# A change to a kernel

A Trainium2 kernel in Tile for eight cores. Each change is traced through the code before it is run; then its result is given, and at the end why.

## The inputs

From the reference program:

~~~python
D_MODEL = 1024
BATCH = 1
SEQ = 256
DEPTH = 2
DEC_BATCH = 1
DEC_SEQ = 512
PAST_LEN = 128
GRID_W = 64
HEAD_DIM = 64
AXIAL_DIM = HEAD_DIM // 2
GQA_HEADS = 8
GQA_KV_HEADS = 2
GQA_GROUP = GQA_HEADS // GQA_KV_HEADS
DIFF_HEADS = 4
DIFF_V_DIM = 2 * HEAD_DIM
GQA_Q = GQA_HEADS * HEAD_DIM
GQA_KV = GQA_KV_HEADS * HEAD_DIM
DIFF_QK = DIFF_HEADS * 2 * HEAD_DIM
DIFF_V = DIFF_HEADS * DIFF_V_DIM
MIX_WIDTH = GQA_Q + DIFF_V
IN_WIDTH = GQA_Q + 2 * GQA_KV + 2 * DIFF_QK + DIFF_V
SPLITS = (GQA_Q, GQA_Q + GQA_KV, GQA_Q + 2 * GQA_KV, GQA_Q + 2 * GQA_KV + DIFF_QK, GQA_Q + 2 * GQA_KV + 2 * DIFF_QK)
D_FF = ((8 * D_MODEL + 3 * 256 - 1) // (3 * 256)) * 256
ROPE_THETA = 10000.0
Q_BLOCK = 128
NORM_EPS = 1e-6
DIFF_NORM_EPS = 1e-5
kernel_name = "hybrid_gqa_axial_diffattn_encoder"
_drawn_inputs = setup_float32
def setup_float32(seed: int = 0) -> dict:
    key = jax.random.key(0)
    ks = jax.random.split(key, 18)
    f32 = jnp.float32
    def gain(k, shape):
        return 1.0 + 0.02 * jax.random.normal(k, shape, f32)
    return {
        "x_prompt": jax.random.normal(ks[0], (BATCH, SEQ, D_MODEL), f32),
        "x_sample": jax.random.normal(ks[1], (DEC_BATCH, DEC_SEQ, D_MODEL), f32),
        "w_in": jax.random.normal(ks[2], (DEPTH, D_MODEL, IN_WIDTH), f32) * D_MODEL ** -0.5,
        "w_out": jax.random.normal(ks[3], (DEPTH, MIX_WIDTH, D_MODEL), f32) * MIX_WIDTH ** -0.5,
        "attn_norm": gain(ks[4], (DEPTH, D_MODEL)),
        "gqa_q_norm": gain(ks[5], (DEPTH, HEAD_DIM)),
        "gqa_k_norm": gain(ks[6], (DEPTH, HEAD_DIM)),
        "diff_lambda_q1": 0.1 * jax.random.normal(ks[7], (DEPTH, HEAD_DIM), f32),
        "diff_lambda_k1": 0.1 * jax.random.normal(ks[8], (DEPTH, HEAD_DIM), f32),
        "diff_lambda_q2": 0.1 * jax.random.normal(ks[9], (DEPTH, HEAD_DIM), f32),
        "diff_lambda_k2": 0.1 * jax.random.normal(ks[10], (DEPTH, HEAD_DIM), f32),
        "diff_sub_norm": gain(ks[11], (DEPTH, DIFF_V_DIM)),
        "ffn_norm": gain(ks[12], (DEPTH, D_MODEL)),
        "w_gate_up": jax.random.normal(ks[13], (DEPTH, D_MODEL, 2 * D_FF), f32) * D_MODEL ** -0.5,
        "w_down": jax.random.normal(ks[14], (DEPTH, D_FF, D_MODEL), f32) * D_FF ** -0.5,
        "final_norm": gain(ks[15], (D_MODEL,)),
    }
def setup_float32(seed=0):
    import zlib
    import numpy as np
    out = dict(_drawn_inputs(seed))
    spreads = {}
    factors = {'gqa_q_norm': 8.0,
     'gqa_k_norm': 8.0,
     'diff_lambda_q2': 4.136,
     'diff_sub_norm': 3.656,
     'ffn_norm': 3.2,
     'final_norm': 2.842}
    for name, (base, spread) in spreads.items():
        noise = np.random.default_rng([zlib.crc32(name.encode()), seed]).standard_normal(out[name].shape)
        drawn = base * np.exp(spread * noise) if base else spread * noise
        out[name] = __import__('jax').numpy.asarray(drawn.astype(out[name].dtype))
    for name, factor in factors.items():
        out[name] = (out[name] * factor).astype(out[name].dtype)
    return out
def setup_inputs():
    return {k: jnp.asarray(v).astype(jnp.bfloat16) for k, v in setup_float32(0).items()}
~~~

## The kernel

This version passes the check below. Lines that stand in the diff are not repeated here, as marked.

~~~python
import math
import numpy as np
from concourse import mybir
import concourse.bass as bass
BF = mybir.dt.bfloat16
FH = mybir.dt.float16
F32 = mybir.dt.float32
AF = mybir.ActivationFunctionType
OP = mybir.AluOpType
AX = mybir.AxisListType
ET = mybir.EngineType
G8 = [list(range(8))]
D = 1024
FF = 352
KS = (128, 128, 96)
NT = (32, 64)
EXPSET = "natural_log_exp_and_others"
def input_shard_spec():
    c = ("core_a", "core_b", "hbm")
    return {
        "x_prompt": (None, c, None),
        "x_sample": (None, c, None),
        "w_down": (None, c, None),
    }
def _angles(pos, dim):
    inv = 10000.0 ** (-np.arange(0, dim, 2, dtype=np.float64) / dim)
    a = pos.astype(np.float64)[:, None] * inv[None, :]
    return np.cos(a), np.sin(a)
def _tables():
    out = np.zeros((128, 2, 768), np.float32)
    for o, n in ((0, 512), (512, 256)):
        t = np.arange(n)
        rc, rs = _angles(t // 64, 32)
        cc, cs = _angles(t % 64, 32)
        tc, ts = _angles(t, 64)
        out[0:64, 0, o:o + n] = np.concatenate([rc, rc, cc, cc], 1).T
        out[0:64, 1, o:o + n] = np.concatenate([-rs, rs, -cs, cs], 1).T
        out[64:128, 0, o:o + n] = np.concatenate([tc, tc], 1).T
        out[64:128, 1, o:o + n] = np.concatenate([-ts, ts], 1).T
    return out.astype(np.float16)
def _mats():
    m = np.zeros((128, 3, 128), np.float16)
    m[:, 0] = np.eye(128)
    for d in range(64):
        m[d, 1, d ^ 16] = 1
        m[64 + d, 1, 64 + (d ^ 32)] = 1
    m[0:64, 2, 0:64] = 1
    return m
def kernel(tc, ins, outs):
    nc = tc.nc
    tab_d = nc.inline_tensor(_tables(), name="rope_tab")
    mat_d = nc.inline_tensor(_mats(), name="mat_tab")
    V, S, P, T = nc.vector, nc.scalar, nc.gpsimd, nc.tensor
    with tc.sbuf_pool(name="cst", bufs=1) as cst, tc.sbuf_pool(name="rcv", bufs=1) as rcv, \
            tc.sbuf_pool(name="act", bufs=1) as act, tc.psum_pool(name="ps", bufs=1) as pp:
        B = [pp.tile([128, 512], F32, name=f"B{i}") for i in range(8)]
        RX = {}
        for s in range(2):
            n = NT[s]
            RX["h", s] = rcv.tile([128, 8, 8, n], FH, name=f"rx_h{s}")
            RX["od", s] = rcv.tile([128, 8, n], FH, name=f"rx_od{s}")
            RX["og", s] = rcv.tile([128, 4, n], FH, name=f"rx_og{s}")
            for hf in range(2):
                RX["y", s, hf] = rcv.tile([128, 8, 4, n], BF, name=f"rx_y{s}{hf}")
        RX["out"] = rcv.tile([96, 8, D], BF, name="rx_out")
        with tc.collective(replica_groups=G8, shared_outs=[t[:] for t in RX.values()], sems=34) as cc, \
                tc.manual_schedule(engines={ET.PE, ET.Activation, ET.DVE, ET.Pool, ET.SP}):
            sem_at = [0]
            def send(dst, src, pattern, kind="rearrange", **kw):
                sem = cc.sems[sem_at[0]]
                sem_at[0] += 1
                inc = cc.remote_dma_broadcast_einops(dst, src, remote_sem=sem, sizes=kw or None, **{kind: pattern})
# ... lines 73 to 93 stand in the diff
            w_g = [cst.tile([128, 8, FF], BF, name=f"w_g{l}") for l in range(2)]
            w_u = [cst.tile([128, 8, FF], BF, name=f"w_u{l}") for l in range(2)]
            w_d = [cst.tile([128, 3, D], BF, name=f"w_d{l}") for l in range(2)]
            kv = (pid & 4) * 16
            dv_ = (pid & 6) * 64
            def ld_win(l, on=None):
                r = ins["w_in"][l].rearrange("(k p) f -> p k f", p=128)
                for i, (dst, off, w) in enumerate((
                        (w_qk[l][:, :, 0:64], pid * 64, 64), (w_qk[l][:, :, 64:128], pid * 64 + 768, 64),
                        (w_qk[l][:, :, 128:192], kv + 512, 64), (w_qk[l][:, :, 192:256], pid * 64 + 1280, 64),
                        (w_v[l][:, :, 0:64], kv + 640, 64), (w_v[l][:, :, 64:192], dv_ + 1792, 128))):
                    i_ = nc.sync.dma_start(out=dst, in_=r[:, :, bass.ds(off, w)])
                    if i == 0 and on is not None:
                        gate(i_, on)
            def ld_gu(l, on=None):
                for o, w in ((0, w_g), (2816, w_u)):
                    i = nc.sync.dma_start(out=w[l][:], in_=ins["w_gate_up"][l, :, bass.ds(pid * FF + o, FF)].rearrange("(k p) f -> p k f", p=128))
                    if o == 0 and on is not None:
                        gate(i, on)
            def ld_wout(l, on):
                i = nc.sync.dma_start(out=w_out[1][:], in_=ins["w_out"][l, 512:1024, :].rearrange("(k p) f -> p k f", p=128))
                gate(i, on)
                for r in range(8):
                    nc.sync.dma_start(out=w_out[0][r * 16:(r + 1) * 16, :, :],
                                      in_=ins["w_out"][l, r * 64:r * 64 + 64, :].rearrange("(a b) f -> b a f", b=16))
            def ld_wd(l):
# ... lines 120 to 138 stand in the diff
            V.memset(eps5[:], 1e-5)
            epsr = cst.tile([128, 1], F32, name="epsr")
            V.memset(epsr[:], 1.0)
            V.memset(epsr[0:64, :], 1e-6)
            one1 = cst.tile([128, 1], F32, name="one1")
            V.memset(one1[:], 1.0)
# ... lines 145 to 150 stand in the diff
                n = NT[s]
                x = xT[s]
                sq = act.tile([128, 8, n], BF, name=f"nsq{s}")
                S.activation(sq[:], x[:] if src is None else src, AF.Square)
                xg = scr[4 + s][:, 0:8 * n].rearrange("p (k l) -> p k l", k=8)
                V.tensor_tensor(xg, x[:] if src is None else src, gT[:, g0:g0 + 8].unsqueeze(2).to_broadcast([128, 8, n]), OP.mult)
                if src is not None:
                    V.tensor_copy(x[:], src)
                yield
                for k in range(8):
                    T.matmul(bank[:, 0:n], ones[:], sq[:, k, :], start=(k == 0), stop=(k == 7))
                rr = act.tile([128, n], F32, name=f"nr{s}")
                S.activation(rr[:], bank[:, 0:n], AF.Ln, bias=eps6[:], scale=1.0 / D)
                S.activation(rr[:], rr[:], AF.Exp, scale=-0.5)
                h = act.tile([128, 8, n], FH, name=f"nh{s}")
                rb = rr[:].unsqueeze(1).to_broadcast([128, 8, n])
                if final:
                    V.tensor_tensor(h[:], xg, rb, OP.mult)
                    yield
                    tp = bank[:].bitcast(FH).rearrange("p (k f) -> p k f", k=8)
                    yo = act.tile([96, D], BF, name="yo")
                    p0 = 0 if s else 64
                    for k in range(8):
                        T.transpose(tp[0:n, k, :], h[:, k, :], idf)
                    for i in range(2):
                        d = yo[p0:p0 + n, i * 512:(i + 1) * 512]
                        src_ = tp[0:n, i * 4:i * 4 + 4, :].rearrange("p k f -> p (k f)")
                        if i:
                            V.tensor_copy(d, src_)
                        else:
                            S.activation(d, src_, AF.Copy)
                    yield
                    Y = RX["out"][p0:p0 + n]
                    send(Y, yo[p0:p0 + n, :], "R p f -> S p R f", kind="repeat")
                    nc.sync.dma_start(out=outs[s][0].rearrange("(r p) f -> p r f", p=n), in_=Y)
                else:
                    for hf in range(2):
                        ks = slice(hf * 4, hf * 4 + 4)
                        V.tensor_tensor(h[:, ks], xg[:, ks], rr[:].unsqueeze(1).to_broadcast([128, 4, n]), OP.mult)
                        send(RX["h", s][:, ks], h[:, ks], "R p k l -> S p k R l", kind="repeat")
                yield
            def drain(g):
# ... lines 193 to 212 stand in the diff
            V.tensor_copy(g4[:], g4p)
# ... lines 214 to 219 stand in the diff
            for l in range(2):
                for i in range(2):
                    for qk in range(2):
                        g = gc[:, i, 2 * qk + l:2 * qk + l + 1]
                        V.tensor_scalar(TB[l][:, i, qk, :], base[:, i, 0:512], g, None, OP.mult)
                        V.tensor_scalar(TB[l][:, i, 2, qk * 256:qk * 256 + 256], base[:, i, 512:768], g, None, OP.mult)
            lp = cst.tile([128, 2, 2, 64], F32, name="lp")
            V.tensor_tensor(lp[:, 0], lamv[:, 0], lamv[:, 1], OP.mult)
            V.tensor_tensor(lp[:, 1], lamv[:, 2], lamv[:, 3], OP.mult)
            ls = cst.tile([128, 2, 2], F32, name="ls")
            V.tensor_reduce(ls[:], lp[:], AX.X, OP.add)
            le = cst.tile([128, 2, 2], F32, name="le")
            S.activation(le[:], ls[:], AF.Exp)
            nlam = cst.tile([128, 2], F32, name="nlam")
            gsub = cst.tile([128, 2], F32, name="gsub")
            for l in range(2):
                li = 0.8 - 0.6 * math.exp(-0.3 * l)
# ... lines 237 to 244 stand in the diff
                    S.activation(raw[:], ps[:], AF.Copy)
                else:
                    V.tensor_copy(raw[:], ps[:])
                S.activation(sq[:], ps[:], AF.Square)
                yield
                T.matmul(rotb[:], perm, raw[:], start=True, stop=True)
                T.matmul(ssb[:], blk[:], sq[:], start=True, stop=True)
                yield
                t1 = act.tile([128, 512], FH, name=f"t1{b}")
                t2 = act.tile([128, 512], FH, name=f"t2{b}")
                rs = act.tile([128, 512], FH, name=f"rs{b}")
                ln = scr[b]
                P.tensor_tensor(t1[:], raw[:], TB[l][:, 0, ci, :], OP.mult)
                S.activation(ln[:], ssb[:], AF.Ln, bias=epsr[:], scale=1.0 / 64)
                V.tensor_tensor(t2[:], rotb[:], TB[l][:, 1, ci, :], OP.mult)
# ... lines 260 to 266 stand in the diff
                for k in range(8):
                    i = T.matmul(bank, w_qk[l][:, k, which * 128:which * 128 + 128],
                                 RX["h", s][:, k].rearrange("p r l -> p (r l)"), start=(k == 0), stop=(k == 7))
                return i
            def v_proj(l, s, j, bank):
                for jj in range(2):
                    for k in range(8):
                        T.matmul(bank[:, jj * 192:jj * 192 + 192],
                                 RX["h", s][:, k].rearrange("p r l -> p (r l)")[:, (j + jj) * 128:(j + jj) * 128 + 128],
                                 w_v[l][:, k, :], start=(k == 0), stop=(k == 7))
            def v_evac(s, j, bank, on_act):
                j0 = j + (0 if s else 4)
                src = bank[:, 0:384].rearrange("p (j f) -> p j f", j=2)
                if on_act:
# ... lines 281 to 296 stand in the diff
                    u = t - 1
# ... lines 298 to 308 stand in the diff
                        S.activation(pT[:, 0:nk], tb[:, 0:nk], AF.Exp)
                        st[u] = pT
                    u = t - 2
                    if 0 <= u < n:
# ... lines 313 to 319 stand in the diff
                            T.matmul(pv, st[u][:, j * 128:j * 128 + 128], Vs[:, j0 + j, vc], start=(j == 0), stop=(j == nj - 1))
                        sc, oc = (128, 0) if kind else (0, 1)
# ... lines 322 to 328 stand in the diff
                        s, kind, i = tiles[u]
# ... lines 330 to 346 stand in the diff
                dv = RX["od", s][:].rearrange("p (h s) l -> p h s l", s=2)
                oc = act.tile([128, 4, n], FH, name=f"oc{s}")
                V.scalar_tensor_tensor(oc[:], dv[:, :, 1, :], nlam[:, l:l + 1], dv[:, :, 0, :], OP.mult, OP.add)
                osq = act.tile([128, 4, n], BF, name=f"osq{s}")
                S.activation(osq[:], oc[:], AF.Square)
                yield
                T.matmul(bank[:, 0:4 * n], ones[:], osq[:], start=True, stop=True)
                yield
                rd = act.tile([128, 4, n], F32, name=f"rd{s}")
                S.activation(rd[:], bank[:, 0:4 * n], AF.Ln, bias=eps5[:], scale=1.0 / 128)
                S.activation(rd[:], rd[:], AF.Exp, scale=-0.5)
                o_ = act.tile([128, 4, n], FH, name=f"on{s}")
                V.scalar_tensor_tensor(o_[:], oc[:], gsub[:, l:l + 1], rd[:], OP.mult, OP.mult)
                on[s] = o_
                yield
            def wout(l, s, bank):
                n = NT[s]
                wb = bank[:, 0:8 * n].rearrange("p (c l) -> p c l", c=8)
                for c in range(8):
                    for k in range(8):
                        kk = (k + 4) % 8
                        rhs = RX["og", s][:, kk, :] if kk < 4 else on[s][:, kk - 4, :]
                        T.matmul(wb[:, c, :], w_out[kk // 4][:, kk % 4, c * 128:(c + 1) * 128], rhs, start=(k == 0), stop=(k == 7))
                V.tensor_tensor(xT[s][:], xT[s][:], wb, OP.add)
            aT = act.tile([128, 3, 768], BF, name="aT")
            def swiglu(s, m, gp, up):
                n, N = KS[m], 8 * NT[s]
# ... lines 374 to 396 stand in the diff
                for i, w in enumerate((w_g[l], w_u[l])):
                    for k in range(8):
                        T.matmul(bank[0:n, i * 256:i * 256 + 256], w[:, k, m * 128:m * 128 + n],
                                 H[:, k].rearrange("p r l -> p (r l)"), start=(k == 0), stop=(k == 7))
                swiglu(0, m, bank[0:n, 0:256], bank[0:n, 256:512])
            def down(l, s, banks):
# ... lines 403 to 452 stand in the diff
                next(rB)
                next(rB)
                v_evac(1, 0, bk(2), True)
                v_proj(l, 1, 2, bk(3))
                v_evac(1, 2, bk(3), True)
                g = qk_proj(l, 0, 0, bk(0)[:, 0:256])
                if l == 0:
                    ld_wout(0, g)
# ... lines 461 to 503 stand in the diff
~~~

## The check

Each version is built for the chip and then run in the instruction-level simulator with its race detector on. The run must end, and the outputs must be finite and agree with the reference within bounds. A version can fail by a data race, a semaphore race, a deadlock, NaN or inf, wrong values, a read of memory that it has not written, or a refusal by the build. The simulator fills memory that was never written with NaN and refuses most reads of bytes that still belong to an earlier tile. Tile gives a tile its slot at its first write; tiles of one tag take their slots in the order in which the code first writes them, while other ready work may be reordered; a deadlock over slots is found when the kernel is built.

## Change 1, to the kernel above

~~~diff
--- before.py
+++ after.py
@@ -73,21 +73,29 @@
                 cc.wait_inc(sem, inc, acquire=[dst])
             def gate(inst, on):
                 tc.add_manual_dep(inst.ins, on.ins.name, mybir.DependencyInfo(mybir.DependencyClass.Sync, mybir.DependencyReason.DATA), reason="pace")
-            pid = nc.sync.partition_id()
             x_tok = [cst.tile([n, D], BF, name=f"x_tok{n}") for n in NT]
             nc.sync.dma_start(out=x_tok[1][:], in_=ins["x_sample"][0])
-            nc.sync.dma_start(out=x_tok[0][:], in_=ins["x_prompt"][0])
+            nc.scalar.dma_start(out=x_tok[0][:], in_=ins["x_prompt"][0])
+            S.preload_act_table_set(EXPSET)
+            pid = nc.sync.partition_id()
+            ones = cst.tile([128, 128], BF, name="ones")
+            V.memset(ones[:], 1.0)
+            hot = cst.tile([128, 512], BF, name="hot")
+            V.memset(hot[:], 0.0)
+            def warm(n, bank):
+                for _ in range(n):
+                    T.matmul(bank[:], ones[:], hot[:], start=True, stop=True)
             mats = cst.tile([128, 3, 128], FH, name="mats")
-            nc.scalar.dma_start(out=mats[:], in_=mat_d[:, :, :])
+            nc.gpsimd.dma_start(out=mats[:], in_=mat_d[:, :, :])
             gv = cst.tile([42, 128], BF, name="gv")
-            nc.scalar.dma_start(out=gv[0:16, :], in_=ins["attn_norm"][:, :].rearrange("l (k p) -> (l k) p", p=128))
-            nc.scalar.dma_start(out=gv[16:32, :], in_=ins["ffn_norm"][:, :].rearrange("l (k p) -> (l k) p", p=128))
-            nc.scalar.dma_start(out=gv[32:40, :], in_=ins["final_norm"][:].rearrange("(k p) -> k p", p=128))
-            nc.scalar.dma_start(out=gv[40:42, :], in_=ins["diff_sub_norm"][:, :])
+            nc.gpsimd.dma_start(out=gv[0:16, :], in_=ins["attn_norm"][:, :].rearrange("l (k p) -> (l k) p", p=128))
+            nc.gpsimd.dma_start(out=gv[16:32, :], in_=ins["ffn_norm"][:, :].rearrange("l (k p) -> (l k) p", p=128))
+            nc.gpsimd.dma_start(out=gv[32:40, :], in_=ins["final_norm"][:].rearrange("(k p) -> k p", p=128))
+            nc.gpsimd.dma_start(out=gv[40:42, :], in_=ins["diff_sub_norm"][:, :])
             gv2 = cst.tile([4, 128], BF, name="gv2")
             V.memset(gv2[:], 1.0)
-            nc.scalar.dma_start(out=gv2[0:2, 0:64], in_=ins["gqa_q_norm"][:, :])
-            nc.scalar.dma_start(out=gv2[2:4, 0:64], in_=ins["gqa_k_norm"][:, :])
+            nc.gpsimd.dma_start(out=gv2[0:2, 0:64], in_=ins["gqa_q_norm"][:, :])
+            nc.gpsimd.dma_start(out=gv2[2:4, 0:64], in_=ins["gqa_k_norm"][:, :])
             w_qk = [cst.tile([128, 8, 256], BF, name=f"w_qk{l}") for l in range(2)]
             w_v = [cst.tile([128, 8, 192], BF, name=f"w_v{l}") for l in range(2)]
             w_out = [cst.tile([128, 4, D], BF, name=f"w_out{i}") for i in range(2)]
@@ -120,19 +128,11 @@
                 nc.sync.dma_start(out=w_d[l][:, 0:2, :], in_=ins["w_down"][l, 0:256, :].rearrange("(k p) f -> p k f", p=128))
                 nc.sync.dma_start(out=w_d[l][0:96, 2, :], in_=ins["w_down"][l, 256:352, :])
             ld_win(0)
-            base = cst.tile([128, 2, 768], FH, name="base")
-            nc.sync.dma_start(out=base[:], in_=tab_d[:, :, :])
-            lamv = cst.tile([128, 4, 2, 64], BF, name="lamv")
-            for i, nm in enumerate(("diff_lambda_q1", "diff_lambda_k1", "diff_lambda_q2", "diff_lambda_k2")):
-                nc.scalar.dma_start(out=lamv[:, i], in_=ins[nm][:, :].unsqueeze(0).to_broadcast([128, 2, 64]))
-            S.preload_act_table_set(EXPSET)
             idf, perm = mats[:, 0, :], mats[:, 1, :]
             idb = cst.tile([128, 128], BF, name="idb")
             V.tensor_copy(idb[:], idf)
             blk = cst.tile([128, 128], BF, name="blk")
             V.tensor_copy(blk[:], mats[:, 2, :])
-            ones = cst.tile([128, 128], BF, name="ones")
-            V.memset(ones[:], 1.0)
             eps6 = cst.tile([128, 1], F32, name="eps6")
             V.memset(eps6[:], 1e-6)
             eps5 = cst.tile([128, 1], F32, name="eps5")
@@ -145,6 +145,15 @@
             Vs = cst.tile([128, 6, 194], FH, name="Vs")
             V.memset(Vs[:, :, 0:1], 1.0)
             V.memset(Vs[:, :, 193:194], 1.0)
+            Qt = {s: cst.tile([128, 8 * NT[s]], FH, name=f"Qt{s}") for s in range(2)}
+            Kt = {}
+            for s in range(2):
+                for kind in range(2):
+                    Kt[s, kind] = cst.tile([128, 8 * NT[s]], FH, name=f"Kt{s}{kind}")
+                    z = slice(0, 64) if kind else slice(64, 128)
+                    V.memset(Kt[s, kind][z, :], 0.0)
+            for i in range(3):
+                V.memset(act.tile([128, 128], FH, name=f"ot{i}")[:], 0.0)
             xT = [cst.tile([128, 8, n], F32, name=f"xT{n}") for n in NT]
             scr = [act.tile([128, 512], F32, name=f"scr{i}") for i in range(6)]
             def norm(s, g0, bank, final=False, src=None):
@@ -193,20 +202,26 @@
                 for _ in g:
                     pass
             gps = B[1][:].bitcast(BF)[:, 0:42]
+            warm(9, B[7])
             T.transpose(gps, gv[:], idb[0:42, 0:42])
             gT = cst.tile([128, 42], F32, name="gT")
             V.tensor_copy(gT[:], gps)
             xps = {}
+            n1 = {}
             for s in (1, 0):
                 n = NT[s]
                 xps[s] = B[2 if s else 3][:].bitcast(BF)[:, 0:8 * n].rearrange("p (k l) -> p k l", k=8)
                 for k in range(8):
                     T.transpose(xps[s][:, k, :], x_tok[s][:, k * 128:(k + 1) * 128], idb[0:n, 0:n])
-            n1 = [norm(s, 0, B[4 + s], src=xps[s]) for s in range(2)]
-            next(n1[1])
-            next(n1[1])
-            next(n1[0])
-            next(n1[0])
+                n1[s] = norm(s, 0, B[4 + s], src=xps[s])
+                next(n1[s])
+                next(n1[s])
+                warm(2, B[7])
+            base = cst.tile([128, 2, 768], FH, name="base")
+            nc.sync.dma_start(out=base[:], in_=tab_d[:, :, :])
+            lamv = cst.tile([128, 4, 2, 64], BF, name="lamv")
+            for i, nm in enumerate(("diff_lambda_q1", "diff_lambda_k1", "diff_lambda_q2", "diff_lambda_k2")):
+                nc.sync.dma_start(out=lamv[:, i], in_=ins[nm][:, :].unsqueeze(0).to_broadcast([128, 2, 64]))
             g4p = B[1][:].bitcast(BF)[:, 64:68]
             T.transpose(g4p, gv2[:], idb[0:4, 0:4])
             g4 = cst.tile([128, 4], FH, name="g4")
@@ -214,6 +229,7 @@
             T.matmul(B[0][:, 0:4], perm, g4[:], start=True, stop=True)
             gc = cst.tile([128, 2, 4], F32, name="gc")
             V.tensor_copy(gc[:, 0], g4[:])
+            warm(8, B[7])
             V.tensor_copy(gc[:, 1], B[0][:, 0:4])
             V.tensor_scalar(gc[:, :, 0:2], gc[:, :, 0:2], 0.125, None, OP.mult)
             TB = [cst.tile([128, 2, 3, 512], FH, name=f"TB{l}") for l in range(2)]
@@ -237,8 +253,7 @@
                 V.tensor_tensor(nlam[:, l:l + 1], le[:, 1, l:l + 1], le[:, 0, l:l + 1], OP.subtract)
                 V.tensor_scalar(nlam[:, l:l + 1], nlam[:, l:l + 1], -li, None, OP.add)
                 V.tensor_scalar(gsub[:, l:l + 1], gT[:, 40 + l:41 + l], 1.0 - li, None, OP.mult)
-            QK = {1: act.tile([128, 2, 512], FH, name="QKs"), 0: act.tile([128, 2, 256], FH, name="QKp")}
-            def rope(l, ci, ps, rotb, ssb, out, b, raw_on_act):
+            def rope(l, ci, ps, rotb, ssb, outs_, b, raw_on_act):
                 raw = act.tile([128, 512], FH, name=f"raw{b}")
                 sq = act.tile([128, 512], BF, name=f"rsq{b}")
                 if raw_on_act:
@@ -260,7 +275,8 @@
                 yield
                 S.activation(rs[:], ln[:], AF.Exp, scale=-0.5)
                 V.tensor_tensor(t1[:], t1[:], t2[:], OP.add)
-                V.tensor_tensor(out, t1[:], rs[:], OP.mult)
+                for o, r, cs in outs_:
+                    V.tensor_tensor(o, t1[r, cs], rs[r, cs], OP.mult)
                 yield
             def qk_proj(l, s, which, bank):
                 n8 = 8 * NT[s]
@@ -281,16 +297,15 @@
                     S.activation(Vs[:, j0:j0 + 2, 1:193], src, AF.Copy)
                 else:
                     V.tensor_copy(Vs[:, j0:j0 + 2, 1:193], src)
-            def attention(l, R, tiles, pre):
+            def attention(l, R, tiles):
                 st = {}
                 n = len(tiles)
                 for t in range(n + 3):
                     if t < n:
                         s, kind, i = tiles[t]
                         nk = 8 * NT[s]
-                        r = slice(64, 128) if kind else slice(0, 64)
                         sb = B[R[2 + t % 2]]
-                        T.matmul(sb[:, 0:nk], QK[s][r, 0, i * 128:i * 128 + 128], QK[s][r, 1, :], start=True, stop=True)
+                        T.matmul(sb[:, 0:nk], Qt[s][:, i * 128:i * 128 + 128], Kt[s, kind][:], start=True, stop=True)
                         nm = act.tile([128, 1], FH, name=f"nm{t % 3}")
                         V.tensor_reduce(nm[:], sb[:, 0:nk], AX.X, OP.max, negate=True)
                         st[t] = nm
@@ -298,11 +313,10 @@
                     if 0 <= u < n:
                         s, kind, i = tiles[u]
                         nk = 8 * NT[s]
-                        r = slice(64, 128) if kind else slice(0, 64)
                         tb = B[R[6 + u % 2]]
                         for j in range(nk // 128):
-                            T.matmul(tb[:, j * 128:j * 128 + 128], QK[s][r, 1, j * 128:j * 128 + 128],
-                                     QK[s][r, 0, i * 128:i * 128 + 128], start=(j == 0), stop=False)
+                            T.matmul(tb[:, j * 128:j * 128 + 128], Kt[s, kind][:, j * 128:j * 128 + 128],
+                                     Qt[s][:, i * 128:i * 128 + 128], start=(j == 0), stop=False)
                         T.matmul(tb[:, 0:nk], st[u][:].to_broadcast([128, 128]),
                                  idf.unsqueeze(1).to_broadcast([128, nk // 128, 128]), start=False, stop=True)
                         pT = act.tile([128, 512], FH, name=f"pT{u % 3}")
@@ -313,7 +327,7 @@
                         s, kind, i = tiles[u]
                         nj = NT[s] // 16
                         M = 128 if kind else 64
-                        pv = B[R[1]][:, (u % 2) * 256:(u % 2) * 256 + M + 1]
+                        pv = B[R[u % 2]][:, 0:M + 1]
                         j0 = 0 if s else 4
                         vc = slice(65, 194) if kind else slice(0, 65)
                         for j in range(nj):
@@ -322,7 +336,10 @@
                         ri = act.tile([128, 1], F32, name=f"ri{u % 3}")
                         V.reciprocal(ri[:], pv[:, sc:sc + 1])
                         ot = act.tile([128, 128], FH, name=f"ot{u % 3}")
-                        V.tensor_scalar(ot[:, 0:M], pv[:, oc:oc + M], ri[:], None, OP.mult)
+                        if s:
+                            S.activation(ot[:, 0:M], pv[:, oc:oc + M], AF.Copy, scale=ri[:])
+                        else:
+                            V.tensor_scalar(ot[:, 0:M], pv[:, oc:oc + M], ri[:], None, OP.mult)
                         st[u] = ot
                     u = t - 3
                     if 0 <= u < n:
@@ -330,17 +347,16 @@
                         M = 128 if kind else 64
                         nj = NT[s] // 16
                         w = 8 * NT[s]
-                        ob = B[R[5]][:].bitcast(FH)[:, 0 if kind else 512:][0:M, 0:w]
-                        T.transpose(ob[:, i * 128:i * 128 + 128], st[u][:, 0:M], idf)
+                        ob = B[R[5]][:].bitcast(FH)[:, 0 if kind else 512:][:, 0:w]
+                        T.transpose(ob[:, i * 128:i * 128 + 128], st[u][:], idf)
                         if i == nj - 1:
                             o = act.tile([M, 8, NT[s]], FH, name=f"o{kind}{s}")
-                            S.activation(o[:].rearrange("p r l -> p (r l)"), ob, AF.Copy)
+                            V.tensor_copy(o[:].rearrange("p r l -> p (r l)"), ob[0:M])
                             if kind:
                                 send(RX["od", s][:], o[:], "R p S l -> S p R l")
                             else:
                                 send(RX["og", s][:], o[:], "R (a b) S l -> S (R b) a l", a=4, b=16)
-                    for f in pre.get(t, ()):
-                        f()
+                    yield
             on = {}
             def combine(l, s, bank):
                 n = NT[s]
@@ -374,23 +390,20 @@
                 e, p = scr[m % 2 if s else 2 + m % 2], scr[2 + m % 2 if s else m % 2]
                 e, p = e[0:n, 0:N], p[0:n, 0:N]
                 S.activation(e, gp, AF.Exp, scale=-1.0)
-                V.tensor_copy(p, up)
-                V.tensor_tensor(p, p, gp, OP.mult)
                 S.activation(e, e, AF.Ln, bias=one1[0:n, :])
                 S.activation(e, e, AF.Exp, scale=-1.0)
                 c0 = 256 if s else 0
-                V.tensor_tensor(aT[0:n, m, c0:c0 + N], e, p, OP.mult)
-            def gu_s(l, banks):
+                V.tensor_tensor(p, e, gp, OP.mult)
+                V.tensor_tensor(aT[0:n, m, c0:c0 + N], p, up, OP.mult)
+            def gu_s(l, m, gb, ub):
                 H = RX["h", 1]
-                for hf in range(2):
-                    for m in range(3):
-                        n = KS[m]
-                        for i, w in enumerate((w_g[l], w_u[l])):
-                            for k in range(hf * 4, hf * 4 + 4):
-                                T.matmul(banks[2 * m + i][0:n, :], w[:, k, m * 128:m * 128 + n],
-                                         H[:, k].rearrange("p r l -> p (r l)"), start=(k == 0), stop=(k == 7))
-                        if hf:
-                            swiglu(1, m, banks[2 * m][0:n, :], banks[2 * m + 1][0:n, :])
+                n = KS[m]
+                for w, b in ((w_g[l], gb), (w_u[l], ub)):
+                    for k in range(8):
+                        i = T.matmul(b[0:n, :], w[:, k, m * 128:m * 128 + n], H[:, k].rearrange("p r l -> p (r l)"),
+                                     start=(k == 0), stop=(k == 7))
+                swiglu(1, m, gb[0:n, :], ub[0:n, :])
+                return i
             def gu_p(l, m, bank):
                 n = KS[m]
                 H = RX["h", 0]
@@ -403,50 +416,61 @@
                 N = 8 * NT[s]
                 c0 = 256 if s else 0
                 per = 1 if s else 2
+                def mm(o, m):
+                    q = (o % per) * 256
+                    T.matmul(banks[o // per][:, q:q + N], w_d[l][0:KS[m], m, o * 128:o * 128 + 128], aT[0:KS[m], m, c0:c0 + N],
+                             start=(m == 0), stop=(m == 2))
+                first = range(0, 4 * per, per)
+                for o in first:
+                    for m in range(2):
+                        mm(o, m)
                 for hf in range(2):
                     ys = act.tile([128, 8, 4, NT[s]], BF, name=f"ys{s}{hf}")
                     for o in range(hf * 4, hf * 4 + 4):
-                        bk = banks[o // per]
-                        q = (o % per) * 256
-                        for m in range(3):
-                            n = KS[m]
-                            T.matmul(bk[:, q:q + N], w_d[l][0:n, m, o * 128:o * 128 + 128], aT[0:n, m, c0:c0 + N],
-                                     start=(m == 0), stop=(m == 2))
-                        dst = ys[:, :, o % 4, :]
-                        src = bk[:, q:q + N].rearrange("p (r l) -> p r l", r=8)
-                        if o % 2:
-                            S.activation(dst, src, AF.Copy)
-                        else:
-                            V.tensor_copy(dst, src)
+                        for m in range(2 if o in first else 0, 3):
+                            mm(o, m)
+                        if o % per == per - 1:
+                            c = o % 4 - per + 1
+                            dst = ys[:, :, c:c + per, :]
+                            src = banks[o // per][:].rearrange("p (c r l) -> p r c l", c=per, r=8)
+                            if (o // per) % 2:
+                                S.activation(dst, src, AF.Copy)
+                            else:
+                                V.tensor_copy(dst, src)
                     send(RX["y", s, hf][:], ys[:], "R p S c l -> S p R c l")
                     yield
-            def rs_sum(s, bank):
+            def rs_sum(s, banks):
                 n = NT[s]
                 for hf in range(2):
-                    sv = bank[:, hf * 4 * n:(hf + 1) * 4 * n]
+                    sv = banks[hf][:, 0:4 * n]
                     for r in range(8):
                         T.matmul(sv, idb[:], RX["y", s, hf][:, r].rearrange("p c l -> p (c l)"), start=(r == 0), stop=(r == 7))
                     xs = xT[s][:, hf * 4:hf * 4 + 4, :]
                     V.tensor_tensor(xs, xs, sv.rearrange("p (c l) -> p c l", c=4), OP.add)
                     yield
             R = [3, 0, 7, 4, 1, 2, 5, 6]
-            tiles = [(s, kind, i) for s in (1, 0) for kind in (1, 0) for i in range(4 if s else 2)]
-            n1p = None
+            tiles = [[(s, kind, i) for kind in (1, 0) for i in range(4 if s else 2)] for s in range(2)]
+            ALL, TOP, BOT = slice(0, 128), slice(0, 64), slice(64, 128)
+            rp = None
             for l in range(2):
                 bk = lambda i: B[R[i]]
+                w5, w2 = slice(0, 512), slice(256, 512)
                 qk_proj(l, 1, 0, bk(0)[:])
-                rA = rope(l, 0, bk(0), bk(4), bk(5), QK[1][:, 0], 0, True)
+                rA = rope(l, 0, bk(0), bk(4), bk(5), [(Qt[1][:], ALL, w5)], 0, True)
                 next(rA)
-                if n1p is not None:
-                    next(n1p[0])
+                if rp is not None:
+                    next(rp)
                 qk_proj(l, 1, 1, bk(1)[:])
-                rB = rope(l, 1, bk(1), bk(6), bk(7), QK[1][:, 1], 1, False)
+                rB = rope(l, 1, bk(1), bk(6), bk(7), [(Kt[1, 1][BOT], BOT, w5), (Kt[1, 0][TOP], TOP, w5)], 1, False)
                 next(rB)
-                if n1p is not None:
-                    drain(n1p[0])
-                    drain(n1p[1])
+                if rp is not None:
+                    drain(rp)
+                    np_ = norm(0, 8, bk(7))
+                    next(np_)
                 next(rA)
                 v_proj(l, 1, 0, bk(2))
+                if rp is not None:
+                    drain(np_)
                 next(rA)
                 next(rB)
                 next(rA)
@@ -461,43 +485,56 @@
                     ld_gu(0)
                     ld_wd(0)
                 qk_proj(l, 0, 1, bk(0)[:, 256:512])
-                rP = rope(l, 2, bk(0), bk(4), bk(0), QK[0][:].rearrange("p a t -> p (a t)"), 0, True)
+                rP = rope(l, 2, bk(0), bk(4), bk(0), [(Qt[0][:], ALL, slice(0, 256)), (Kt[0, 1][BOT], BOT, w2),
+                                                      (Kt[0, 0][TOP], TOP, w2)], 0, True)
                 next(rP)
-                v_proj(l, 0, 0, bk(1))
-                v_evac(0, 0, bk(1), True)
+                as_ = attention(l, R, tiles[1])
                 cs = combine(l, 1, bk(4))
-                step = lambda g_: (lambda: next(g_))
-                attention(l, R, tiles, {0: [step(rP)], 1: [step(rP)], 2: [step(rP)],
-                                        9: [step(cs)], 10: [step(cs)], 11: [step(cs)],
-                                        13: [lambda: wout(l, 1, bk(4))]})
+                for t in range(11):
+                    next(as_)
+                    if t < 3:
+                        next(rP)
+                    if 7 < t:
+                        next(cs)
+                    if t == 9:
+                        v_proj(l, 0, 0, bk(3))
+                        v_evac(0, 0, bk(3), False)
+                ap = attention(l, R, tiles[0])
+                next(ap)
+                wout(l, 1, bk(4))
                 n2 = norm(1, 16 + 8 * l, bk(4))
                 next(n2)
+                next(ap)
+                next(ap)
+                next(n2)
+                for _ in ap:
+                    pass
                 cp = combine(l, 0, bk(0))
-                next(n2)
+                next(cp)
+                i = gu_s(l, 0, bk(6), bk(7))
                 drain(cp)
                 wout(l, 0, bk(0))
-                n2p = norm(0, 16 + 8 * l, bk(0))
-                drain(n2p)
-                drain(n2)
-                gu_s(l, [bk(6), bk(7), bk(2), bk(3), bk(1), bk(4)])
-                gu_p(l, 0, bk(5))
                 if l == 0:
-                    ld_win(1, g)
-                    ld_wout(1, g)
+                    ld_win(1, i)
+                    ld_wout(1, i)
                     ld_gu(1)
                     ld_wd(1)
+                n2p = norm(0, 16 + 8 * l, bk(0))
+                next(n2p)
+                gu_s(l, 1, bk(2), bk(3))
+                drain(n2p)
+                gu_s(l, 2, bk(1), bk(4))
                 drain(down(l, 1, [bk(6), bk(7), bk(2), bk(3), bk(1), bk(4), bk(6), bk(7)]))
-                gu_p(l, 1, bk(2))
-                rss = rs_sum(1, bk(0))
-                next(rss)
-                drain(rss)
-                nn = norm(1, 8 if l == 0 else 32, bk(5), final=(l == 1))
+                gu_p(l, 0, bk(2))
+                gu_p(l, 1, bk(3))
+                drain(rs_sum(1, [bk(0), bk(5)]))
+                nn = norm(1, 8 if l == 0 else 32, bk(0), final=(l == 1))
                 next(nn)
-                gu_p(l, 2, bk(3))
+                gu_p(l, 2, bk(1))
                 drain(nn)
-                drain(down(l, 0, [bk(1), bk(4), bk(6), bk(7)]))
-                n1p = (rs_sum(0, bk(0)), norm(0, 8 if l == 0 else 32, bk(5), final=(l == 1)))
+                drain(down(l, 0, [bk(4), bk(6), bk(7), bk(5)]))
+                R = [R[i] for i in (2, 3, 1, 4, 6, 7, 5, 0)]
+                rp = rs_sum(0, [bk(7), bk(6)])
                 if l == 1:
-                    drain(n1p[0])
-                    drain(n1p[1])
-                R = [R[i] for i in (2, 3, 1, 4, 6, 7, 5, 0)]
+                    drain(rp)
+                    drain(norm(0, 32, bk(5), final=True))
~~~

### Trace

1. The diff, hunk by hunk.
   - Setup: `x_tok[0]` moves to the ACT queue, and the norm and `mats` loads move to GpSimd. `ones` is created earlier, and `hot` and `warm` (matmuls into a bank) are new.
   - The `base`, `lamv` and `preload_act_table_set` lines move.
   - New `Qt` and `Kt` const tiles, with half of each `Kt` zeroed. Three `act.tile(..., name=f"ot{i}")` are memset.
   - The first norms are issued per stream, with warm-ups in B[7].
   - `rope` writes a list of outputs; `QK` is gone.
   - `attention` is a generator with zero-padded K=128. `pv` alternates B[R[0]] and B[R[1]]. `ot` is evacuated on ACT for s=1. The transpose reads all of `ot`, and `ob` spans 128 partitions.
   - `swiglu`, `gu_s`, `down` and `rs_sum` are rearranged.
   - The main loop has a new order, banks and gates.

2. Moved loads. `pid` is first used in `ld_win`, later than its new line. `base` is read by `TB` and `lamv` by `lp`, both after the new loads. `warm(9, B[7])` reads `ones` and `hot`, both memset above. The GpSimd DMAs cast nothing and touch no PSUM. The remaining reads of these tiles are served by Tile's dependencies.

3. Space. Added per partition: `Qt` 1536, `Kt` 3072, `hot` 1024, which is 5632 bytes. Removed: `QK` 3072. The net growth is 2560 bytes, and the growth is small.

4. Q and K. For s=1, `[(Kt[1, 1][BOT], BOT, w5), (Kt[1, 0][TOP], TOP, w5)]` fills rows 64:128 of kind 1 and 0:64 of kind 0. The memset uses `z = slice(0, 64) if kind`, the other half. For s=0, `rP` takes columns 0:256 for q and `w2` for k. These tiles are made once, so the zeros persist over both layers, and the padded products add only zero.

5. Rope trips. The printed yields number four. `rA` is advanced four times, `rB` four, and `rP` once plus t=0,1,2. At t=2 `pv` for u=0 writes B[R[0]], which `rP` also uses for `ssb`. Does that overwrite an unread value? The `Ln` of `ssb` stands before the third yield, so it is issued at t=1. The bank is free.

6. PSUM in `attention`. `pv` uses `B[R[u % 2]]`, one group per bank, evacuated in the same trip. `v_proj(l, 0, 0, bk(3))` runs at t=9. Scores end at t=7 with eight tiles, so R[3] is no longer needed. `combine` uses R[4], which attention does not name.

7. The `ot` tile. The setup runs `V.memset(act.tile([128, 128], FH, name=f"ot{i}")[:], 0.0)` for i=0..2. In the loop `ot = act.tile([128, 128], FH, name=f"ot{u % 3}")` is called afresh each trip, then `ot[:, 0:M]` is written and `st[u][:]` is read whole. Are columns 64:128 written when M=64?
   - `tiles[1]` holds kind 1 at i=0..3 (u=0..3), then kind 0 (u=4..7).
   - u=0: slot ot0, M=128, all 256 bytes per partition written. u=1: ot1, all written. u=3: ot0 again, all written.
   - u=4: kind 0, M=64, slot ot1. A new tile takes the slot of u=1 at its first write, `S.activation(ot[:, 0:M], ...)`, which covers bytes 0:128.
   - At t=7, `T.transpose(ob[:, i * 128:i * 128 + 128], st[u][:], idf)` reads bytes 0:256. Bytes 128:256 were last written by the tile of u=1, and no line writes them under the new tile.

8. Does the memset close that? It writes an anonymous tile of the same tag, which loses the slot to u=0, 1 and 2 respectively. With `bufs=1` the slot carries old bytes, finite ones, but they belong to an earlier tile. The former code read `st[u][:, 0:M]` only. The simulator refuses most reads of bytes still belonging to an earlier tile, so this read is likely refused in layer 0, at u=4 of stream 1. The numbers would have been harmless: each column of `ot` becomes its own output partition, and `ob[0:M]` drops partitions 64:128. That does not remove the read.

9. Other operands. `S.activation(..., AF.Copy, scale=ri[:])` takes a [128,1] scale, legal by the Trainium skill's page on ScalarE. In `swiglu` each product has one PSUM input (`gp`, then `up`), within the limit on the Trainium skill's PSUM page.

10. `down`, s=0, per=2. The `first` loop opens o=0,2,4,6 with m=0,1, one open group per bank. Then o=0 gets m=2 before o=1 starts with `start=True` in the same bank. By the Trainium skill's PSUM page a start clears bits, not data, so o=0's finished sum stays. The copy at o=1 takes c=0:2, at o=3 c=2:4. For s=1, o=6 and o=7 reuse the banks of o=0 and o=1, evacuated in hf=0.

11. Collectives. Sends: 4 at the start, 12 in each layer, 4 for the next norms and 2 final ones, 34 in all, equal to `sems=34`. Does `h` for s=1 overwrite a remote reader? It follows `wout(l, 1)`, which needs every core's `od` and `og`, produced after their projections of that stream. For s=0 the new `n2p` follows `combine(l, 0)` in the same way. The next `h` follows `rs_sum`, which needs every core's `y`, made after all its gate and up matmuls.

12. Layer boundary. `rp` uses the permuted R[7] and R[6]. It is drained before the second `next(rB)`, which writes these banks; `np_` is drained before that too. `ld_wout(1, i)` stands after `wout(l, 0)`, so the shared `w_out` tiles are read before the reload is issued.

13. Weighing. Banks, semaphores and operands close on printed lines. The partly written `ot` tile read whole does not, and it happens on every schedule, in the first attention pass. NaN is unlikely, since the slot holds old finite values, and wrong values would be confined to discarded partitions. The forecast is a refused read of another tile's bytes.

Verdict before the run: it reads memory that it has not written, or goes out of bounds (chance of passing: 17 in 100).

### Result

The version passed the check.

## Why change 1 passed

A near version was refused by the build:

~~~text
AssertionError: tensor_tensor: in0 and in1 cannot both be in PSUM; an instruction reads at most one non-scalar input from PSUM (copy one to SBUF first)
~~~

From that version to this one:

~~~diff
--- before.py
+++ after.py
@@ -391,9 +391,9 @@
                 e, p = e[0:n, 0:N], p[0:n, 0:N]
                 S.activation(e, gp, AF.Exp, scale=-1.0)
-                V.tensor_tensor(p, up, gp, OP.mult)
                 S.activation(e, e, AF.Ln, bias=one1[0:n, :])
                 S.activation(e, e, AF.Exp, scale=-1.0)
                 c0 = 256 if s else 0
-                V.tensor_tensor(aT[0:n, m, c0:c0 + N], e, p, OP.mult)
+                V.tensor_tensor(p, e, gp, OP.mult)
+                V.tensor_tensor(aT[0:n, m, c0:c0 + N], p, up, OP.mult)
             def gu_s(l, m, gb, ub):
                 H = RX["h", 1]
@@ -466,5 +466,5 @@
                 if rp is not None:
                     drain(rp)
-                    np_ = norm(0, 8, bk(5))
+                    np_ = norm(0, 8, bk(7))
                     next(np_)
                 next(rA)
@@ -513,4 +513,6 @@
                 next(cp)
                 i = gu_s(l, 0, bk(6), bk(7))
+                drain(cp)
+                wout(l, 0, bk(0))
                 if l == 0:
                     ld_win(1, i)
@@ -518,6 +520,4 @@
                     ld_gu(1)
                     ld_wd(1)
-                drain(cp)
-                wout(l, 0, bk(0))
                 n2p = norm(0, 16 + 8 * l, bk(0))
                 next(n2p)
~~~

The place where the near version was refused is `swiglu`, where `gp` and `up` are both PSUM slices. The near version multiplied them directly with `V.tensor_tensor(p, up, gp, OP.mult)`, and the build refused it: "in0 and in1 cannot both be in PSUM". The rule comes from the message. The PSUM page cited in step 9 agrees, adding that on the chip the second such input reads as zeros. Here `V.tensor_tensor(p, e, gp, OP.mult)` pairs SBUF `e` with `gp`, and `V.tensor_tensor(aT[0:n, m, c0:c0 + N], p, up, OP.mult)` pairs SBUF `p` with `up`. Each has one PSUM input, and the product is still `e * gp * up`. The removed `V.tensor_copy(p, up)` had served the same purpose.

The near version differs in two more places, which the message does not report, since the build stopped first. By the code both matter. With `norm(0, 8, bk(5))`, `drain(np_)` would write the bank that holds `ssb` of `rA` before its `Ln` reads it; `bk(7)` is not written by `rB` until later. With `wout(l, 0, bk(0))` after the reloads, `ld_wout(1, i)` would overwrite the shared `w_out` tiles before layer 0 had read them for stream 0.

The whole-width read `st[u][:]` after `ot[:, 0:M]` with M=64 also ran without refusal. In the simulator's view it was acceptable; the printed lines do not show by which rule. Its values cannot matter: a transpose keeps columns of `ot` on separate output partitions, so columns 64:128 land on partitions 64:128, and `ob[0:M]` drops them. The setup memsets, then the M=128 tiles, leave those bytes finite.

The trace in hindsight. Step 8 went wrong, resting on step 7. Step 7's facts hold: u=4 takes `ot1` after u=1, and `T.transpose(ob[:, i * 128:i * 128 + 128], st[u][:], idf)` reads columns that the new tile did not write. Step 8 then took it that the simulator refuses this read of bytes that belong to an earlier tile. That was assumed, not traced, and the forecast in step 13 repeats it. The run accepted the read. Why is not settled by the result.

`V.memset(act.tile([128, 128], FH, name=f"ot{i}")[:], 0.0)` covers the full width of exactly these tags, and `ob[0:M]` discards the extra partitions; both bear on the values, not on whether the read is refused.

Step 9 named the real risk in `swiglu` and closed it correctly. The counts recheck: 34 sends, 2560 bytes of growth, four advances each of `rA`, `rB` and `rP`. No second fault was named. Step 2 has a harmless slip: `pid` is first used in `kv = (pid & 4) * 16`, which stands before `ld_win` but still after the new line of `pid`.

To carry over. When a gate and an up product are fused straight from PSUM, check that each VectorE `tensor_tensor` has at most one PSUM tensor input. When a re-used tag is written in part and read whole, trace the old bytes, and take a refusal as likely, not certain: the simulator refuses most such reads.
